# A change to a kernel

A Trainium2 kernel in raw Bass. Each change is traced through the code before it is run; then its result is given, and at the end why.

## The inputs

From the reference program:

~~~python
D_MODEL = 1024
BATCH = 1
SEQ = 1024
DEPTH = 1
HEAD = 64
RMS_EPS = 1e-6
A_WIDTH = D_MODEL
A_HEADS = A_WIDTH // HEAD
DECAY_LORA = 64
ICL_LORA = 64
GATE_LORA = 128
VRES_LORA = 32
A_COLS = 3 * A_WIDTH + DECAY_LORA + ICL_LORA + GATE_LORA
A_SPLITS = (A_WIDTH, 2 * A_WIDTH, 3 * A_WIDTH, 3 * A_WIDTH + DECAY_LORA, 3 * A_WIDTH + DECAY_LORA + ICL_LORA)
GN_EPS = 64e-5
DILATION_GROUPS = ((128, 1), (512, 4), (2048, 16))
B_HEADS_PER_GROUP = 4
B_HEADS = B_HEADS_PER_GROUP * len(DILATION_GROUPS)
B_WIDTH = B_HEADS * HEAD
B_OUT = B_HEADS_PER_GROUP * HEAD
B_COLS = 3 * B_WIDTH
DIL_BLOCK = 128
ROPE_THETA = 10000.0
C_WIDTH = D_MODEL
C_GROUPS = 8
C_CHUNK = 128
C_COLS = 2 * C_WIDTH
LN_EPS = 1e-5
N_BRANCHES = 3
GATE_COLS = N_BRANCHES * D_MODEL
IN_COLS = A_COLS + B_COLS + C_COLS + GATE_COLS
IN_SPLITS = (A_COLS, A_COLS + B_COLS, A_COLS + B_COLS + C_COLS)
N_GROUPS = 4
EXPERTS_PER_GROUP = 8
N_EXPERTS = N_GROUPS * EXPERTS_PER_GROUP
TOP_K = 2
~~~

The reference program's inputs, by name, type and shape:

~~~text
x: float32 [1, 1024, 1024]
norm_mix: float32 [1, 1024]
w_in: float32 [1, 1024, 10752]
mu_a: float32 [1, 3328]
w_decay0: float32 [1, 1024]
w_decay2: float32 [1, 64, 1024]
a0: float32 [1, 1024]
a2: float32 [1, 64, 1024]
g2: float32 [1, 128, 1024]
k_k: float32 [1, 1024]
k_a: float32 [1, 1024]
r_k: float32 [1, 16, 64]
lnx_w: float32 [1, 1024]
lnx_b: float32 [1, 1024]
vres_mu: float32 [0, 32]
vres_w1: float32 [0, 1024, 32]
vres_w2: float32 [0, 32, 1024]
vres_b: float32 [0, 1024]
sgu_ln_w: float32 [1, 1024]
sgu_ln_b: float32 [1, 1024]
sgu_ws: float32 [1, 8, 128, 128]
sgu_bs: float32 [1, 8, 128]
gate_b: float32 [1, 3, 1024]
w_pa: float32 [1, 1024, 1024]
w_pb: float32 [1, 256, 1024]
w_pc: float32 [1, 1024, 1024]
w_out: float32 [1, 1024, 1024]
norm_ffn: float32 [1, 1024]
router_grp: float32 [1, 1024, 4]
router_grp_b: float32 [1, 4]
router_exp: float32 [1, 1024, 32]
router_exp_b: float32 [1, 32]
moe_w1: float32 [1, 32, 1024, 512]
moe_w3: float32 [1, 32, 1024, 512]
moe_w2: float32 [1, 32, 512, 1024]
norm_final: float32 [1024]
~~~

## The kernel

This version passes the check below. Parts that the changes do not touch are left out, as marked.

~~~python
from contextlib import ExitStack
import concourse.bass as bass
from concourse import mybir
import numpy as np
F32 = mybir.dt.float32
I32 = mybir.dt.int32
U32 = mybir.dt.uint32
U8 = mybir.dt.uint8
ALU = mybir.AluOpType
ACT = mybir.ActivationFunctionType
AX = mybir.AxisListType
ds = bass.ds
P = 128
T = 1024
D = 1024
KT = D // P
NT = T // P
HALF = 512
# ... lines 19 to 33 left out
WIDE_UNITS = (*range(LEAD_UNITS), LAST_WINDOW, SIDE_UNITS - 1)
# ... lines 35 to 41 left out
B_WIDTH = 3 * B_OUT
# ... lines 43 to 59 left out
STATIC_HALVES = 2
STATIC = len(STATIC_EXPERTS)
# ... lines 62 to 75 left out
def unit_order():
# ... lines 77 to 84 left out
    first = [(tuple(range(STATIC_HALVES)), 0)] + [((r,), r - shared) for r in range(STATIC_HALVES, STATIC)]
# ... lines 86 to 91 left out
ROWS = {}
# ... lines 93 to 97 left out
N_ROWS = _n
# ... lines 99 to 147 left out
        self.sem, self.names, self.lead, self.seen = sem, names, lead, 0
# ... lines 149 to 154 left out
    def after(self, name, i=0):
        return (i + self.lead) * len(self.names) + self.names.index(name) + 1
class Kit:
    def __init__(self, nc, tag, ctx, cleared_later=None):
        self.nc, self.tag, self.ctx, self.cleared_later = nc, tag, ctx, cleared_later
    def sb(self, name, shape, dt=F32):
        return self.ctx.enter_context(self.nc.sbuf_tensor(f"{self.tag}_{name}", shape, dt))
    def ps(self, name, shape, dt=F32):
        return self.ctx.enter_context(self.nc.psum_tensor(f"{self.tag}_{name}", shape, dt))
    def sem(self, name):
        if self.cleared_later is not None:
            self.cleared_later.append(self.nc.alloc_semaphore(f"{self.tag}_{name}"))
            return self.cleared_later[-1]
        return self.ctx.enter_context(self.nc.semaphore(f"{self.tag}_{name}"))
    def steps(self, name, names, lead=1):
        return Steps(self.sem(name), names, lead)
# ... lines 171 to 266 left out
def phase_rwkv(nc, pp, x, table_rows, w_in, w_decay2, a2, g2, cd, hT, table, ident, ya_d, z_channel, z_token, blocks_g, blocks_t, blocks_n, w0, spare_w, w0_in, w1, w1_in, qkv_mm, TS):
    marks = []
    with ExitStack() as ctx:
# ... lines 270 to 296 left out
        G = k.sb("G", [P, M, 2, CH])
# ... lines 298 to 306 left out
        HK = KT // 2
        T1, T2, T3, T4 = (TS[:, i, :, :] for i in range(4))
# ... lines 309 to 348 left out
        first = ROWS["w_decay0"][0]
# ... lines 350 to 425 left out
        def corner(u, tile, lower):
            if u == FREE_TILES:
                return wt[tile][:, HK * lower:HK * lower + HK, :]
            return raw_of(u)[:, HK * lower:HK * lower + HK, tile * P:(tile + 1) * P]
# ... lines 430 to 477 left out
        spare = G[:, :, :, :].rearrange("p m a n -> p (m a n)")
# ... lines 479 to 551 left out
        def _(pe):
            def project(bank, w, h):
                for kt in range(KT):
                    mm = pe.matmul(pp[:, bank, :], w[:, kt, :], hT[:, kt, h * HALF:(h + 1) * HALF],
                                   start=kt == 0, stop=kt == KT - 1)
                return mm
# ... lines 558 to 562 left out
            B11, B21, B22 = hT[:, 0:HK, 0:HALF], hT[:, HK:KT, 0:HALF], hT[:, HK:KT, HALF:T]
            def factors(u, name):
                s1, s2, s3, s4 = sums_of(u)
# ... lines 566 to 968 left out
        def _(act):
            def pair_copy_to(p, name):
                product, dst = {"x": ("M2", half(kx, 0)), "e1": ("M6", half(kx, 1)), "e2": ("M7", half(r_of(p), 1)),
# ... lines 972 to 1207 left out
        def _(pool):
            def pair_weight_sums(p):
# ... lines 1210 to 1214 left out
                s1, s2, s4 = (pair_sum(i) for i in range(3))
# ... lines 1216 to 1240 left out
        def _(dve):
            dve.tensor_scalar(lom[:, :], table[:, mu + 24:mu + 26], -1.0, 1.0, ALU.mult, ALU.add).then_inc(lora_dve, 1)
            dve.tensor_scalar(omp[:, :], table[:, first:first + 8 * N_PAIR], -1.0, 1.0, ALU.mult, ALU.add).then_inc(omp_set, 1)
            B11, B12, B21, B22 = (hT[:, HK * lower:HK * lower + HK, h * HALF:(h + 1) * HALF] for lower in range(2) for h in range(2))
# ... lines 1245 to 1255 left out
            def pair_add(p, name):
                product, copy, dst = {"C11": ("M1", "x", half(kx, 0)), "C22": ("M5", "e2", half(r_of(p), 1)),
# ... lines 1258 to 1272 left out
            def side_sums(u, names=("S1", "S3", "S2", "S4")):
                s1, s2, s3, s4 = sums_of(u)
                if names[0] == "S1":
                    raw_landed(dve, u)
                    if u:
                        dve.wait_ge(side_mm, max(side_product(u - 1, n) for n in ("M5", "M6", "M3")) + 1 if u > 1 else 1)
# ... lines 1279 to 1288 left out
                        side_step(dve.tensor_tensor(s4, corner(u, 0, 1), s2, ALU.subtract), u, "S4")
            def side_add(u, name):
                dst, product, after = {"C11": ("x", "M2" if u in WIDE_UNITS else "M1", "x"), "F": ("e1", "M5", "e1"),
                                       "C22": ("e2", "M5", "e2"), "C12": ("e1", "M3", "e1")}[name]
                dve.wait_ge(side_mm, side_product(u, product) + 1)
# ... lines 1294 to 1358 left out
                dve.tensor_tensor(kx[:, :], kx[:, :], pinv[:, :], ALU.mult).then_inc(PV["kt"], 1)
# ... lines 1360 to 1399 left out
            def invert(p):
# ... lines 1401 to 1404 left out
                for i in range(1, GRID):
# ... lines 1406 to 1408 left out
                    if n:
                        dve.wait_ge(PV["step"], n)
                    dve.tensor_tensor(out, left, right, ALU.mult).then_inc(PV["step"], 1)
                    dve.wait_ge(PV["step"], n + 1)
                    dve.tensor_reduce(tb[:, i, 0:i], out, AX.X, ALU.add).then_inc(PV["step"], 1)
                    n += 2
                dve.wait_ge(PV["step"], n)
# ... lines 1416 to 1437 left out
            def gated(p):
                dve.wait_ge(PV["Yb"], p + 1)
                for h in range(2):
                    dve.wait_ge(PM["g"], 2 * p + h + 1)
                    dve.tensor_tensor(half(y_out, h), half(Y, h), pp[:, 5 + h if p + 1 < PAIRS else 3 * h, :], ALU.mult).then_inc(PV["Yg"], 1)
# ... lines 1443 to 1465 left out
            def chunks(p, g, other):
# ... lines 1467 to 1479 left out
                dve.wait_ge(PM["T4"], n + 1)
# ... lines 1481 to 1617 left out
def phase_qkv(nc, pp, w_in, w_pc, w0, w0_in, z_u, z_v, ws, bs, ln_w, ln_b, cd, hT, ident, QK, VS, yC, y_extra, rows, w1, w1_in, mm_done, token_sums):
    with ExitStack() as ctx:
# ... lines 1620 to 1623 left out
        HK = KT // 2
# ... lines 1625 to 1634 left out
        w_s = [k.sem(f"w_s{u}") for u in range(4)]
# ... lines 1636 to 1655 left out
        V = {n: k.sem(f"dve_{n}") for n in ("sin", "cos", "rot", "stats", "mean", "eps", "rstd", "norm", "w", "b", "bias", "out")}
        marks = {}
# ... lines 1658 to 1660 left out
        m1 = [free[:, (8 + u) * HALF:(9 + u) * HALF] for u in range(2)]
        T1, T2, T3, T4 = (token_sums[:, i, :, :] for i in range(4))
# ... lines 1663 to 1668 left out
        def product(q, name):
            return len(QKV_ORDER) * q + (QKV_ORDER if q else QKV_FIRST).index(name) + 1
        def bank(q, name):
            if (q, name) == (0, "M4"):
                return pp[:, QKV_BANKS, :]
            return pp[:, (len(QKV_ORDER) * q + QKV_ORDER.index(name)) % QKV_BANKS, :]
        def corner(n, lower):
            tile = tiles[n % 4] if n > 1 else (w0, w1)[n]
            return tile[:, HK * lower:HK * lower + HK, :]
        def columns(h):
            return slice(h * HALF, (h + 1) * HALF)
        def weights_landed(engine, n):
            if n > 1:
                engine.wait_ge(w_s[n % 4], 16 * (n // 4) + (16 if n % 4 > 1 else 0))
            else:
                engine.wait_ge((w0_in, w1_in)[n], 16)
        B11, B21, B22 = hT[:, 0:HK, columns(0)], hT[:, HK:KT, columns(0)], hT[:, HK:KT, columns(1)]
        @block.vector
        def _(dve):
# ... lines 1688 to 1692 left out
            def after(name):
                dve.wait_ge(sums, marks[name])
            def weight_sums(q):
                a, b = 2 * q, 2 * q + 1
                s1, s2, s3, s4 = Ss[q % 2]
                weights_landed(dve, a)
                weights_landed(dve, b)
                if q >= 2:
                    dve.wait_ge(mm_done, product(q - 2, "M7"))
# ... lines 1702 to 1707 left out
            def rotary(n):
# ... lines 1709 to 1712 left out
                dve.tensor_tensor(QK[:, n, :], QK[:, n, :], cos[:, :], ALU.mult).then_inc(V["cos"], 1)
                dve.wait_ge(V["sin"], n + 1)
                dve.wait_ge(V["cos"], n + 1)
                dve.tensor_tensor(QK[:, n, :], QK[:, n, :], t2[:, :], ALU.add).then_inc(V["rot"], 1)
# ... lines 1717 to 1752 left out
            for q in range(UNITS_QK):
                a, b, m = 2 * q, 2 * q + 1, m1[q % 2]
                dve.wait_ge(m1_s, q + 1)
                dve.wait_ge(mm_done, product(q, "M2"))
                op(dve.tensor_tensor(QK[:, a, columns(0)], m, bank(q, "M2"), ALU.add), f"C11{q}")
                if 1 <= q <= VB:
                    normalise(q - 1)
                dve.wait_ge(mm_done, product(q, "M6"))
                op(dve.tensor_tensor(QK[:, a, columns(1)], m, bank(q, "M6"), ALU.add), f"E1{q}")
# ... lines 1762 to 1765 left out
                dve.wait_ge(mm_done, product(q, "M7"))
                after(f"E1{q}")
                op(dve.tensor_tensor(QK[:, b, columns(0)], QK[:, a, columns(1)], bank(q, "M7"), ALU.add), f"E2{q}")
                op(dve.tensor_tensor(QK[:, a, columns(1)], QK[:, a, columns(1)], bank(q, "M5"), ALU.add), f"F{q}")
                after(f"E2{q}")
                op(dve.tensor_tensor(QK[:, b, columns(1)], QK[:, b, columns(0)], bank(q, "M5"), ALU.add), f"C22{q}")
                after(f"F{q}")
                op(dve.tensor_tensor(QK[:, a, columns(1)], QK[:, a, columns(1)], bank(q, "M3"), ALU.add), f"C12{q}")
                after(f"C22{q}")
                dve.wait_ge(mm_done, product(q, "M4"))
                op(dve.tensor_tensor(QK[:, b, columns(0)], QK[:, b, columns(0)], bank(q, "M4"), ALU.add), f"C21{q}")
# ... lines 1777 to 1786 left out
        def _(sp):
            def weights(n):
                sp.dma_start(tiles[n % 4], weight_columns(w_in, COL_B + n * P, P)).then_inc(w_s[n % 4], 16)
# ... lines 1790 to 1796 left out
            for dst, src in ((cos, "rope_cos"), (sin, "rope_sin"), (causal[:, :], "causal")):
                sp.dma_start(dst, cd[src]).then_inc(const_in, 16)
# ... lines 1799 to 1802 left out
            def swap(n):
                if n:
                    sp.wait_ge(V["rot"], n)
                for a in range(4):
                    b = a ^ 1
                    sp.dma_start(t2[32 * a:32 * a + 32, :], QK[32 * b:32 * b + 32, n, :]).then_inc(swapped, 16)
            for q in range(UNITS_QK):
                sp.wait_ge(sums, marks[f"C12{q}"])
                swap(2 * q)
                sp.wait_ge(mm_done, product(q, "M4"))
# ... lines 1813 to 1817 left out
                else:
                    for h in range(2):
                        sp.dma_start(yC[:, 4 * h:4 * h + 4, :], z_u[h * HALF:(h + 1) * HALF, :].rearrange("(k p) t -> p k t", p=P)).then_inc(u_in[h], 16)
# ... lines 1821 to 1823 left out
            sp.dma_start(w0, weight_columns(w_pc, 0, P)).then_inc(w0_in, 16)
# ... lines 1825 to 1835 left out
            sp.wait_ge(w0_in, 32)
# ... lines 1837 to 1841 left out
        def _(pe):
            def multiply(q, name, left, right):
                n = len(QKV_ORDER) * q + QKV_ORDER.index(name) - QKV_BANKS
                if n >= 0 and (q, name) != (0, "M4"):
                    read = QKV_LAST_READ[QKV_ORDER[n % len(QKV_ORDER)]]
                    if read == "M1" or n == QKV_BANKS:
                        pe.wait_ge(m1_s, n // len(QKV_ORDER) + 1)
                    else:
                        pe.wait_ge(sums, marks[f"{read}{n // len(QKV_ORDER)}"])
                for c in range(HK):
                    mm = pe.matmul(bank(q, name), left[:, c, :], right[:, c, :], start=c == 0, stop=c == HK - 1)
                mm.then_inc(mm_done, 1)
# ... lines 1854 to 1877 left out
            for q in range(UNITS_QK):
                a, b = 2 * q, 2 * q + 1
                s1, s2, s3, s4 = Ss[q % 2]
# ... lines 1881 to 1897 left out
                pe.wait_ge(sums, marks[f"S4{q}"])
# ... lines 1899 to 1908 left out
        def _(act):
# ... lines 1910 to 1912 left out
            def gelu_channel(kt):
                act.wait_ge(u_in[kt // 4], 16)
                act.activation(yC[:, kt, :], yC[:, kt, :], ACT.Gelu).then_inc(u_act, 1)
# ... lines 1916 to 1918 left out
            for q in range(UNITS_QK):
                act.wait_ge(mm_done, product(q, "M1"))
                if q >= 2:
                    act.wait_ge(sums, marks[f"E1{q - 2}"])
                act.activation(m1[q % 2], bank(q, "M1"), ACT.Copy).then_inc(m1_s, 1)
# ... lines 1924 to 1926 left out
            for n in range(24):
                act.wait_ge(values_mm, n + 1)
                name = ("M2", "M6", "M7", "M5", "M3", "M4")[n % QKV_BANKS]
                act.activation(VS[:, n, :], bank(UNITS_QK - 1, name)[:, 0:B_OUT], ACT.Copy).then_inc(values_out, 1)
# ... lines 1931 to 1952 left out
OUT_W = B_OUT + 2 * B_GROUP_HEADS
def attention_tiles():
    tiles = []
# ... lines 1956 to 1962 stand in the diff
        TILES = attention_tiles()
        ROUNDS = len(TILES) // 2
        QUARTERS = 4 * 2 * KT
# ... lines 1966 to 1972 left out
        wp = [k.sb(f"wp{u}", [P, KT, P]) for u in range(2)]
        cw = k.sb("cw", [P, 3, NT, H])
        cm = k.sb("cm", [P, 3, NT, H])
# ... lines 1976 to 1982 stand in the diff
        wp_in = [k.sem(f"wp_in{u}") for u in range(2)]
        gate_in = [k.sem(f"gate_in{h}") for h in range(2)]
        gate_ok = k.sem("gate_ok")
        ya_in = k.sem("ya_in")
        pc_mm = k.sem("pc_mm")
        pc_out = k.sem("pc_out")
        S = k.sem("scores")
# ... lines 1990 to 1992 left out
        V = {n: k.sem(f"dve_{n}") for n in ("mask", "max", "m", "neg", "rden", "O")}
# ... lines 1994 to 2025 left out
        def _(sp):
            sp.dma_start(mask_two[:, :], cd["mask_two"]).then_inc(const_in, 16)
            sp.dma_start(mask_pair[:, :], cd["mask_pair"]).then_inc(const_in, 16)
            def weights(kt):
                sp.dma_start(wp[kt % 2][:, :, :], weight_columns(w_pc, kt * P, P)).then_inc(wp_in[kt % 2], 16)
            weights(1)
            weights(2)
            for h in range(2):
                sp.dma_start(mT[:, 4 * h:4 * h + 4, :], z_gate[h * HALF:(h + 1) * HALF, :].rearrange("(k p) t -> p k t", p=P)).then_inc(gate_in[h], 16)
            loaded = 3
            for r in range(ROUNDS):
# ... lines 2037 to 2041 left out
                if 2 <= r < 6:
                    part = slice(2 * (r - 2), 2 * (r - 1))
                    sp.dma_start(yA[:, part, :], ya_d.rearrange("(k p) t -> p k t", p=P)[:, part, :]).then_inc(ya_in, 16)
# ... lines 2045 to 2050 left out
            for g in range(3):
                sp.dma_start(cb[:, g, :, :], scratch[g].rearrange("(n p) c -> p n c", p=P)).then_inc(back, 16)
# ... lines 2053 to 2056 left out
            sp.dma_start(wp0[:, 0:KT, :], weight_columns(w_pa, 0, P)).then_inc(wp0_in, 16)
            sp.dma_start(wp0[:, KT:, :], weight_columns(w_pb, 0, P)).then_inc(wp0_in, 16)
            sp.wait_ge(ya_in, 64)
            sp.wait_ge(wp0_in, 32)
        @block.tensor
        def _(pe):
            def quarters():
                for n in range(2 * KT):
                    kt, h = n // 2, n % 2
                    for quarter in range(4):
                        if quarter == 0:
                            if h == 0 and kt:
                                pe.wait_ge(wp_in[kt % 2], 16 * ((kt + 1) // 2))
                            elif h == 0:
                                pe.wait_ge(w0_in, 32)
                            if n >= 4:
                                pe.wait_ge(pc_out, n - 3)
# ... lines 2074 to 2083 left out
            for r in range(ROUNDS):
# ... lines 2085 to 2096 left out
                for u, n, group, j, windows, blk in pair(r):
                    pe.wait_ge(A["e"], H * n + H)
                    for h in range(H):
                        for wi in range(windows):
                            mm = pe.transpose(score_tile(u, h, wi),
                                              sm[u][:, h, wi * P:(wi + 1) * P], ident[:, :])
                    mm.then_inc(PT, 1)
                fill(TURNS)
                for u, n, group, j, windows, blk in pair(r):
                    pe.wait_ge(A["PT"], n + 1)
                    for h in range(H):
                        for wi in range(windows):
                            mm = pe.matmul(pp[:, 2 * u, h * HEAD:(h + 1) * HEAD], sm[u][:, h, wi * P:(wi + 1) * P],
                                           VS[:, value_tile(group, j, wi, windows, blk), h * HEAD:(h + 1) * HEAD],
# ... lines 2111 to 2116 stand in the diff
                    mm = pe.transpose(pp[:, c * 2 + n // 4, (n % 4) * P:(n % 4 + 1) * P],
                                      yt[:, n, c * P:(c + 1) * P], ident[:, :])
            mm.then_inc(CM, 1)
        @block.scalar
        def _(act):
            def queries(r):
                for u, n, group, j, windows, blk in pair(r):
                    if r:
                        act.wait_ge(S, n - 1)
                    src = moving_tokens(QK[:, group * 2:group * 2 + 2, :], group, j, blk)
                    act.activation(q[u][:, :, :], src.rearrange("p a r l -> p a (r l)"), ACT.Copy).then_inc(A["q"], 1)
            def gate(kt):
                act.wait_ge(gate_in[kt // 4], 16)
                act.activation(mT[:, kt, :], mT[:, kt, :], ACT.Sigmoid, bias=table[:, gate_c + kt:gate_c + kt + 1]).then_inc(gate_ok, 1)
# ... lines 2131 to 2154 left out
        def _(dve):
            dve.wait_ge(const_in, 32)
            def channel_gate(n):
# ... lines 2158 to 2161 left out
                dve.tensor_tensor(dst, pp[:, 4 + n % 4, :], dst, ALU.mult).then_inc(pc_out, 1)
# ... lines 2163 to 2197 left out
            step = [0]
            def link(ins):
                step[0] += 1
                ins.then_inc(CV, 1)
                dve.wait_ge(CV, step[0])
# ... lines 2203 to 2220 left out
                link(dve.tensor_tensor(outputs(g), outputs(g), cw[:, g, :, :].unsqueeze(3).to_broadcast([P, NT, H, HEAD]),
                                       ALU.mult))
            link(dve.tensor_tensor(yt, cb[:, 0, :, 0:B_OUT], cb[:, 1, :, 0:B_OUT], ALU.add))
# ... lines 2224 to 2233 stand in the diff
        HK = KT // 2
        zg = [k.sb(f"zg{u}", [P, 2, T]) for u in range(2)]
        wp = [wp0] + [k.sb(f"wp{u}", [P, KT + 2, P]) for u in range(1, 4)]
        T1, T2, T3, T4 = (spare[:, i // 2, (i % 2) * HK * HALF:(i % 2 + 1) * HK * HALF].rearrange("p (k n) -> p k n", k=HK) for i in range(4))
# ... lines 2238 to 2257 stand in the diff
            return slice(h * HALF, (h + 1) * HALF)
        B11, B12, B21, B22 = (yA[:, HK * lower:HK * lower + HK, columns(h)] for lower in range(2) for h in range(2))
        @block.vector
        def _(dve):
# ... lines 2262 to 2266 left out
            def after(name):
                dve.wait_ge(V, marks[name])
            def weight_sums(q):
                a, b = 2 * q, 2 * q + 1
                s1, s2, s3, s4 = Ss[q % 2]
                dve.wait_ge(w_s[a % 4], 32 * (a // 4) + 32)
                dve.wait_ge(w_s[b % 4], 32 * (b // 4) + 32)
                if q >= 2:
                    dve.wait_ge(mm_done, product(q - 2, "M7"))
                op(dve.tensor_tensor(s1, corner(b, 0), corner(b, 1), ALU.add), f"S1{q}")
                op(dve.tensor_tensor(s3, corner(a, 0), corner(b, 0), ALU.subtract), f"S3{q}")
                after(f"S1{q}")
                op(dve.tensor_tensor(s2, s1, corner(a, 0), ALU.subtract), f"S2{q}")
                after(f"S2{q}")
                op(dve.tensor_tensor(s4, corner(a, 1), s2, ALU.subtract), f"S4{q}")
            def gated(x, kt, h, b, name):
                dve.wait_ge(gates, 2 * kt + b + 1)
# ... lines 2284 to 2289 stand in the diff
                dve.wait_ge(gates, 2 * kt + b + 1)
                if ("pr", b) in marks:
                    dve.wait_ge(V, marks["pr", b])
                op(dve.tensor_tensor(pr[b], bank, zg[kt % 2][:, b, columns(h)], ALU.mult), f"mult{name}")
                after(f"mult{name}")
                dst = mT[:, kt, columns(h)]
                if (kt, h) in marks:
# ... lines 2297 to 2303 stand in the diff
            op(dve.tensor_tensor(T2, B22, T1, ALU.subtract), "T2")
            op(dve.tensor_tensor(T3, B22, B12, ALU.subtract), "T3")
            after("T2")
            op(dve.tensor_tensor(T4, B21, T2, ALU.subtract), "T4")
            for q in range(Q):
                u, a, b = q % 2, 2 * q, 2 * q + 1
                dve.wait_ge(m1_s, q + 1)
                dve.wait_ge(mm_done, product(q, "M2"))
                if q >= 2:
                    after(f"addC21{q - 2}")
                op(dve.tensor_tensor(e3[u], m1[u], bank(q, "M2"), ALU.add), f"C11{q}")
                after(f"C11{q}")
                gated(e3[u], a, 0, 0, f"C11{q}")
                dve.wait_ge(mm_done, product(q, "M6"))
                if q >= 2:
                    after(f"addC12{q - 2}")
# ... lines 2320 to 2325 stand in the diff
                op(dve.tensor_tensor(e3[u], e1[u], bank(q, "M7"), ALU.add), f"E2{q}")
                after(f"E2{q}")
                op(dve.tensor_tensor(e1[u], e1[u], bank(q, "M5"), ALU.add), f"F{q}")
                op(dve.tensor_tensor(m1[u], e3[u], bank(q, "M5"), ALU.add), f"C22{q}")
                after(f"F{q}")
                op(dve.tensor_tensor(e1[u], e1[u], bank(q, "M3"), ALU.add), f"C12{q}")
                after(f"C22{q}")
# ... lines 2333 to 2348 stand in the diff
                for kt in (2 * q, 2 * q + 1):
                    u = kt % 4
                    if q >= 2:
                        sp.wait_ge(mm_done, product(q - 2, "PB3"))
                    if kt:
                        sp.dma_start(wp[u][:, 0:KT, :], weight_columns(w_pa, kt * P, P)).then_inc(w_s[u], 16)
                        sp.dma_start(wp[u][:, KT:, :], weight_columns(w_pb, kt * P, P)).then_inc(w_s[u], 16)
            def gates_in(q):
                for u in range(2):
                    if q:
                        sp.wait_ge(V, marks[f"multPB{2 * u + 1}{q - 1}"])
                    src = z_gates[0:2 * D, :].rearrange("(b k p) t -> p b k t", b=2, p=P)[:, :, 2 * q + u, :]
# ... lines 2361 to 2364 left out
            sp.dma_start(wo, w_out.rearrange("(k p) n -> p k n", p=P)).then_inc(wo_in, 16)
            for q in range(1, Q):
                gates_in(q)
                if q + 1 < Q:
                    weights(q + 1)
            sp.wait_ge(wo_in, 16)
        @block.tensor
        def _(pe):
# ... lines 2373 to 2379 stand in the diff
                for c in range(HK):
                    mm = pe.matmul(out, left[:, c, :], right[:, c, :], start=c == 0, stop=c == HK - 1)
                mm.then_inc(mm_done, 1)
            def branch_b(q, n):
                kt, h = 2 * q + n // 2, n % 2
                out = claim(q, f"PB{n}")
                for c in range(2):
                    mm = pe.matmul(out, wp[kt % 4][:, KT + c, :], yB[:, c, columns(h)], start=c == 0, stop=c == 1)
                mm.then_inc(mm_done, 1)
# ... lines 2389 to 2403 stand in the diff
                multiply(q, "M7", s3, T3)
# ... lines 2405 to 2414 stand in the diff
                act.wait_ge(g_s[kt % 2], 16 * (kt // 2) + 16)
                for b in range(2):
                    col = gate_b + b * KT + kt
                    act.activation(zg[kt % 2][:, b, :], zg[kt % 2][:, b, :], ACT.Sigmoid, bias=table[:, col:col + 1]).then_inc(gates, 1)
            for q in range(Q):
                act.wait_ge(mm_done, product(q, "M1"))
                if q >= 2:
                    act.wait_ge(V, marks[f"addC22{q - 2}"])
                act.activation(m1[q % 2], bank(q, "M1"), ACT.Copy).then_inc(m1_s, 1)
                sigmoids(2 * q)
                sigmoids(2 * q + 1)
def phase_out(nc, x, wr_g, wr_e, rb_g, rb_e, norm_ffn, cd, mT, wo, wo_in, free, ident, x2_d, h2_d, nf,
              slot_u, wts, unit_i, extra_i, tok_u, moe):
    with ExitStack() as ctx:
        k = Kit(nc, "out", ctx)
# ... lines 2430 to 2451 left out
        pp = moe["pp"]
# ... lines 2453 to 2461 left out
        first = k.sem("first")
        C = moe["routed"]
        A = k.steps("act", ["squares", "root"], 2)
        V = k.steps("dve", ["x2", "mean", "rstd", "h2", "hb", "logits"], 2)
        block = ctx.enter_context(nc.Block())
        marks, step = moe["marks"], moe["step"]
# ... lines 2468 to 2476 left out
        def _(dve):
            V.start(dve)
            def link(ins, name=None):
# ... lines 2480 to 2482 left out
                dve.wait_ge(C, step[0])
# ... lines 2484 to 2504 left out
            def residual(t):
# ... lines 2506 to 2508 left out
                dve.tensor_tensor(xt[u], bank2(2 * u), xt[u], ALU.add).then_inc(V.mark("x2"), 1)
                dve.wait_ge(A.sem, A.after("squares", t))
                dve.tensor_scalar(st[u][:, 1:2], st[u][:, 0:1], 1.0 / D, RMS_EPS, ALU.mult, ALU.add).then_inc(V.mark("mean"), 1)
# ... lines 2512 to 2546 left out
            dve.wait_ge(first, 1)
            link(dve.tensor_copy(tok_u[:, 0:2], pp[:, 0:2, 0:1].rearrange("p b o -> p (b o)")), "first")
        @block.sync
        def _(sp):
# ... lines 2551 to 2558 left out
            for name in ROUTE_TABLES:
                sp.dma_start(cst[name][:, :], cd[name]).then_inc(in_s, 16)
            for t in range(NT):
                u = t % 2
                rows = slice(t * P, t * P + P)
                sp.wait_ge(V.sem, V.after("x2", t))
# ... lines 2565 to 2573 left out
                sp.wait_ge(h2_out[u], 16 * NT // 2)
        @block.gpsimd
        def _(pool):
            pool.memset(wr[:, :, :], 0.0).then_inc(cleared, 1)
# ... lines 2578 to 2584 stand in the diff
                                   wo[:, kt, h * HALF:(h + 1) * HALF], start=kt == 0, stop=kt == KT - 1)
                return mm
            def turn(t):
                pe.wait_ge(V.sem, V.after("h2", t))
                pe.wait_ge(V.sem, V.after("hb", t - 1))
                for kt in range(KT):
                    mm = pe.transpose(bank2(4)[:, kt * P:(kt + 1) * P], h2[t % 2][:, kt * P:(kt + 1) * P], ident[:, :])
# ... lines 2592 to 2607 left out
            def early(ts):
                for t in ts:
                    for b, name, hot in ((0, "halves", halves_at[:, t, :, :].rearrange("p h n -> p (h n)")), (1, "whole", whole_at[:, t, :])):
                        pe.wait_ge(C, marks[f"{name}{t}"])
# ... lines 2612 to 2619 stand in the diff
                if t >= 1:
                    logit(t - 1)
                project(t, 1, range(3, KT)).then_inc(proj, 1)
                if t >= 2:
# ... lines 2624 to 2637 left out
            early(range(NT - 1, NT)).then_inc(first, 1)
        @block.scalar
        def _(act):
            A.start(act)
            for t in range(NT):
                u = t % 2
                act.wait_ge(V.sem, V.after("x2", t))
# ... lines 2645 to 2663 left out
def phase_experts(nc, moe, w_d, h2_d, y_d, x2_d, x2, nf, ident, tok_u, unit_i, extra_i, slot_u, wts, norm_final, out, spare):
    with ExitStack() as ctx:
# ... lines 2666 to 2674 left out
        pp = moe["pp"]
# ... lines 2676 to 2689 left out
        C, marks, step = moe["routed"], moe["marks"], moe["step"]
        ids_set, placed, ranked, exps = (k.sem(n) for n in ("ids_set", "placed", "ranked", "exps"))
        xg, x_s, ring, w_s = moe["xg"], moe["x_s"], moe["ring"], moe["w_s"]
# ... lines 2693 to 2705 left out
        V = k.steps("more_dve", ["xT", "hid"], 2)
        Q = k.steps("more_pool", ["ix"], 2)
# ... lines 2708 to 2743 left out
        def _(dve):
# ... lines 2745 to 2750 left out
            def link(ins, name=None):
# ... lines 2752 to 2754 left out
                dve.wait_ge(C, step[0])
# ... lines 2756 to 2836 left out
            for n in range(N + 1):
# ... lines 2838 to 2850 left out
                if n == 0:
# ... lines 2852 to 2854 left out
                    for i, t in enumerate(PE_TILES):
                        for j in range(2):
                            dve.tensor_scalar(diag[i][j], ident[:, :], wts[:, j, t:t + 1], None, ALU.mult).then_inc(spread, 1)
# ... lines 2858 to 2874 left out
            def normalise(t):
# ... lines 2876 to 2879 left out
                dve.scalar_tensor_tensor(out=x2[:, t, :], in0=total, scalar=st[:, t, 3:4], in1=gain, op0=ALU.mult, op1=ALU.mult).then_inc(scaled, 1)
# ... lines 2881 to 2895 left out
        def _(sp):
# ... lines 2897 to 2900 left out
            for i, (w, r) in enumerate(loads):
# ... lines 2902 to 2907 left out
                sp.dma_start(dst, w_d[w][ds(e, 1), :, :].rearrange("a (p k) n -> p (a k) n", p=P)).then_inc(w_s[i % RING], 16)
            for s in X2_SLOTS:
                last_use(sp, s)
            sp.dma_start(x2[:, :, :], x2_d.rearrange("(t p) n -> p t n", p=P)).then_inc(x2_in, 16)
# ... lines 2912 to 2923 left out
            for t in range(NT):
                sp.wait_ge(scaled, t + 1)
                sp.dma_start(out[t * P:(t + 1) * P, :], x2[:, t, :]).then_inc(stored, 16)
            sp.wait_ge(stored, 16 * NT)
        @block.gpsimd
        def _(pool):
# ... lines 2930 to 2942 left out
            def body(i):
                pool.wait_ge(M.sem, M.after("turn", i - 1))
                pool.tensor_copy(ix[:, :], tok_u[:, ds(i + UNITS, 1)]).then_inc(Q.mark("ix"), 1)
                pool.wait_ge(Q.sem, Q.after("ix", i))
# ... lines 2947 to 2960 left out
        def _(pe):
# ... lines 2962 to 2999 left out
            def spin(n):
                pe.wait_ge(w_s[0], 16)
# ... lines 3002 to 3011 left out
            pe.matmul(rank_pp, moe["ones"][0:E, :], above[0:E, :], start=True, stop=True).then_inc(ranked, 1)
# ... lines 3013 to 3074 left out
        def _(act):
# ... lines 3076 to 3106 left out
            for t in range(NT):
                if t in PE_TILES:
                    act.wait_ge(summed, PE_TILES.index(t) + 1)
# ... lines 3110 to 3113 left out
                total = bank2(summed_bank(t)) if t in PE_TILES else x2[:, t, :]
                act.activation(junk, total, ACT.Square, accum_out=st[:, t, 0:1]).then_inc(squares, 1)
                act.wait_ge(squares, t + 1)
                act.activation(st[:, t, 2:3], st[:, t, 0:1], ACT.Sqrt, bias=st[:, t, 1:2], scale=1.0 / D).then_inc(roots, 1)
def program(nc, d, c, out):
    with ExitStack() as ctx:
        k = Kit(nc, "main", ctx)
        ident = k.sb("ident", [P, P])
        table = k.sb("table", [P, N_ROWS])
# ... lines 3123 to 3128 left out
        with ExitStack() as mixers:
            k = Kit(nc, "mix", mixers)
            hT = k.sb("hT", [P, KT, T])
            wp0, wp0_in, w0_in = k.sb("wp0", [P, KT + 2, P]), k.sem("wp0_in"), k.sem("w0_in")
# ... lines 3133 to 3140 stand in the diff
            with ExitStack() as attention:
                ka = Kit(nc, "att", attention)
                QK = ka.sb("QK", [P, 2 * B_WIDTH // P, T])
# ... lines 3144 to 3152 stand in the diff
                ring = [own_ring[:, s, :] for s in range(RING - 6)]
                ring += [yC[:, 4 * s:4 * s + 4, :].rearrange("p k n -> p (k n)") for s in range(2)]
                ring += [mT[:, 4 * s:4 * s + 4, :].rearrange("p k n -> p (k n)") for s in range(2)]
# ... lines 3156 to 3162 stand in the diff
                moe["lists"] = {name: kw.sb(name, [P, ROUTE_TABLES[name]])
                                for name in ("extra_ids", "expert_ids", "thresholds", "block_start", "slot_back", "token_ids", "ones", "rank_key", "rank_col")}
# ... lines 3165 to 3171 stand in the diff
                def fetch(engine, i):
                    w, rank = expert_loads()[0][i]
                    assert rank < STATIC
                    dst = ring[i].rearrange("p (k n) -> p k n", k=KT if w != "w2" else FF // P)
                    engine.dma_start(dst, w_d[w][STATIC_EXPERTS[rank]].rearrange("(p k) n -> p k n", p=P)).then_inc(moe["w_s"][i], 16)
                moe["fetch"] = fetch
                phase_out(nc, d["x"], d["router_grp"], d["router_exp"], d["router_grp_b"], d["router_exp_b"], d["norm_ffn"], c,
                          mT, wo, wo_in, yAB, ident, d["x2"], d["h2"], nf, slot_u, wts, unit_i, extra_i, tok_u, moe)
                phase_experts(nc, moe, w_d, d["h2"], d["y"], d["x2"], mT, nf, ident, tok_u, unit_i, extra_i, slot_u, wts, d["norm_final"], out,
                              yAB[:, PAIRS:, :])
def kernel(**inputs):
# ... lines 3183 to 3192 left out
    d["x"] = give("x", inputs["x"].reshape(T, D))
# ... lines 3194 to 3209 left out
~~~

## The check

Each version is built for the chip and then run in the instruction-level simulator with its race detector on. The run must end, and the outputs must be finite and agree with the reference within bounds. A version can fail by a data race, a semaphore race, a deadlock, NaN or inf, wrong values, a read of memory that it has not written, or a refusal by the build. The simulator fills memory that was never written with NaN and refuses most reads of bytes that still belong to an earlier tile.

## Change 1, to the kernel above

~~~diff
--- before.py
+++ after.py
@@ -1956,7 +1956,7 @@
     for group, first, count, windows, blk in SEGMENTS:
         tiles += [(group, first + i, windows, blk) for i in range(max(count, 1))]
     return tiles
-def phase_attend(nc, cd, scratch, z_gate, w_pc, ya_d, QK, VS, ident, table, yA, yB, yC, mT, w_pa, w_pb, wp0, wp0_in, w0_in):
+def phase_attend(nc, pp, cd, scratch, z_gate, w_pc, ya_d, QK, VS, ident, table, yA, yB, yC, mT, w_pa, w_pb, wp0, wp0_in, w0_in, merge_mm):
     with ExitStack() as ctx:
         k = Kit(nc, "attn", ctx)
         H = B_GROUP_HEADS
@@ -1976,7 +1976,6 @@
         flat = QK[:, :, :].rearrange("p a t -> p (a t)")
         cb = flat[:, 0:3 * NT * OUT_W].rearrange("p (g n c) -> p g n c", g=3, n=NT)
         yt = flat[:, 3 * NT * OUT_W:3 * NT * OUT_W + NT * B_OUT].rearrange("p (n c) -> p n c", n=NT)
-        pp = k.ps("pp", [P, 8, HALF])
         const_in = k.sem("const_in")
         stored = [k.sem(f"stored{u}") for u in range(2)]
         back = k.sem("back")
@@ -2111,6 +2110,12 @@
                                            start=wi == 0, stop=wi == windows - 1)
                     mm.then_inc(PV, 1)
             fill(QUARTERS - ROUNDS * (SCORES + TURNS))
+            pe.wait_ge(wp0_in, 32)
+            pe.wait_ge(ya_in, 64)
+            pe.wait_ge(pc_out, 2 * KT - 3)
+            for c in range(KT // 2):
+                mm = pe.matmul(pp[:, MERGE_BANK, :], wp0[:, c, :], yA[:, c, 0:HALF], start=c == 0, stop=c == KT // 2 - 1)
+            mm.then_inc(merge_mm, 1)
             pe.wait_ge(CV, 13)
             for n in range(NT):
                 for c in range(2):
@@ -2224,10 +2229,13 @@
             link(dve.tensor_tensor(yt, yt, cb[:, 2, :, 0:B_OUT], ALU.add))
             for n in rest[2:]:
                 channel_gate(n)
+MERGE_BANK = 4
+MERGE_START = ("M1", "M2", "M5", "M6", "M3", "M7", "PB0", "PB1", "M4", "PB2", "PB3")
+MERGE_END = ("M1", "M5", "M2", "M6", "PB0", "PB1", "PB2", "PB3", "M7", "M3", "M4")
 MERGE_ORDER = ("M1", "M5", "M2", "M6", "M3", "M7", "PB0", "PB1", "M4", "PB2", "PB3")
 LAST_READ = {"M1": "C11", "M5": "C22", "M2": "C11", "M6": "E1", "M3": "C12", "M7": "E2", "PB0": "multPB0", "PB1": "multPB1", "M4": "C21",
              "PB2": "multPB2", "PB3": "multPB3"}
-def phase_merge(nc, z_gates, w_pa, w_pb, yA, yB, table, mT, w_out, wo, wo_in, wp0, wp0_in, spare):
+def phase_merge(nc, pp, z_gates, w_pa, w_pb, yA, yB, table, mT, w_out, wo, wo_in, wp0, wp0_in, spare, mm_done):
     with ExitStack() as ctx:
         k = Kit(nc, "merge", ctx)
         Q = KT // 2
@@ -2238,20 +2246,20 @@
         Ss = [[spare[:, 2, (4 * u + i) * HALF:(4 * u + i + 1) * HALF].rearrange("p (k n) -> p k n", k=HK) for i in range(4)] for u in range(2)]
         m1, e1, e3 = ([spare[:, 3, (2 * i + u) * HALF:(2 * i + u + 1) * HALF] for u in range(2)] for i in range(3))
         pr = [spare[:, 3, (6 + b) * HALF:(7 + b) * HALF] for b in range(2)]
-        pp = k.ps("pp", [P, 8, HALF])
         w_s = [wp0_in] + [k.sem(f"w_s{u}") for u in range(1, 4)]
         g_s = [k.sem(f"g_s{u}") for u in range(2)]
-        mm_done = k.sem("products")
         gates = k.sem("gates")
         m1_s = k.sem("m1_copied")
         V = k.sem("dve")
         block = ctx.enter_context(nc.Block())
         gate_b = ROWS["gate_b"][0]
         marks = {}
+        def order(q):
+            return MERGE_END if q == Q - 1 else MERGE_START if q == 0 else MERGE_ORDER
         def product(q, name):
-            return len(MERGE_ORDER) * q + MERGE_ORDER.index(name) + 1
+            return len(MERGE_ORDER) * q + order(q).index(name) + 1
         def bank(q, name):
-            return pp[:, (product(q, name) - 1) % 8, :]
+            return pp[:, (product(q, name) - 1 + MERGE_BANK) % 8, :]
         def corner(kt, lower):
             return wp[kt % 4][:, HK * lower:HK * lower + HK, :]
         def columns(h):
@@ -2284,6 +2292,8 @@
                 op(dve.tensor_tensor(x, x, zg[kt % 2][:, b, columns(h)], ALU.mult), f"mult{name}")
                 after(f"mult{name}")
                 dst = mT[:, kt, columns(h)]
+                if (kt, h) in marks:
+                    dve.wait_ge(V, marks[kt, h])
                 op(dve.tensor_tensor(dst, dst, x, ALU.add), f"add{name}")
                 marks[kt, h] = marks[f"add{name}"]
             def gated_bank(bank, kt, h, b, name):
@@ -2297,7 +2307,10 @@
                     dve.wait_ge(V, marks[kt, h])
                 op(dve.tensor_tensor(dst, dst, pr[b], ALU.add), f"add{name}")
                 marks["pr", b] = marks[kt, h] = marks[f"add{name}"]
-            dve.wait_ge(w_s[0], 32)
+            def branch_b(q, ns):
+                for n in ns:
+                    dve.wait_ge(mm_done, product(q, f"PB{n}"))
+                    gated_bank(bank(q, f"PB{n}"), 2 * q + n // 2, n % 2, 1, f"PB{n}{q}")
             op(dve.tensor_tensor(T1, B12, B11, ALU.subtract), "T1")
             weight_sums(0)
             after("T1")
@@ -2320,6 +2333,8 @@
                 op(dve.tensor_tensor(e1[u], m1[u], bank(q, "M6"), ALU.add), f"E1{q}")
                 if q + 1 < Q:
                     weight_sums(q + 1)
+                else:
+                    branch_b(q, range(4))
                 dve.wait_ge(mm_done, product(q, "M7"))
                 after(f"E1{q}")
                 after(f"addC11{q}")
@@ -2333,16 +2348,14 @@
                 gated(m1[u], b, 1, 0, f"C22{q}")
                 after(f"C12{q}")
                 gated(e1[u], a, 1, 0, f"C12{q}")
-                for n in range(2):
-                    dve.wait_ge(mm_done, product(q, f"PB{n}"))
-                    gated_bank(bank(q, f"PB{n}"), a, n, 1, f"PB{n}{q}")
+                if q + 1 < Q:
+                    branch_b(q, range(2))
                 dve.wait_ge(mm_done, product(q, "M4"))
                 op(dve.tensor_tensor(e3[u], e3[u], bank(q, "M4"), ALU.add), f"C21{q}")
                 after(f"C21{q}")
                 gated(e3[u], b, 0, 0, f"C21{q}")
-                for n in range(2, 4):
-                    dve.wait_ge(mm_done, product(q, f"PB{n}"))
-                    gated_bank(bank(q, f"PB{n}"), b, n - 2, 1, f"PB{n}{q}")
+                if q + 1 < Q:
+                    branch_b(q, range(2, 4))
         @block.sync
         def _(sp):
             def weights(q):
@@ -2373,7 +2386,8 @@
             def claim(q, name):
                 n = product(q, name) - 1 - 8
                 if n >= 0:
-                    pe.wait_ge(V, marks[LAST_READ[MERGE_ORDER[n % len(MERGE_ORDER)]] + str(n // len(MERGE_ORDER))])
+                    q_then = n // len(MERGE_ORDER)
+                    pe.wait_ge(V, marks[LAST_READ[order(q_then)[n % len(MERGE_ORDER)]] + str(q_then)])
                 return bank(q, name)
             def multiply(q, name, left, right):
                 out = claim(q, name)
@@ -2389,15 +2403,28 @@
             for q in range(Q):
                 a, b = 2 * q, 2 * q + 1
                 s1, s2, s3, s4 = Ss[q % 2]
-                pe.wait_ge(w_s[a % 4], 32 * (a // 4) + 32)
-                multiply(q, "M1", corner(a, 0), B11)
+                if q:
+                    pe.wait_ge(w_s[a % 4], 32 * (a // 4) + 32)
+                    multiply(q, "M1", corner(a, 0), B11)
+                else:
+                    multiply(q, "M2", corner(a, 1), B21)
                 pe.wait_ge(V, marks[f"S1{q}"])
                 pe.wait_ge(V, marks["T1"])
                 multiply(q, "M5", s1, T1)
-                multiply(q, "M2", corner(a, 1), B21)
+                if q:
+                    multiply(q, "M2", corner(a, 1), B21)
                 pe.wait_ge(V, marks[f"S2{q}"])
                 pe.wait_ge(V, marks["T2"])
                 multiply(q, "M6", s2, T2)
+                pe.wait_ge(w_s[b % 4], 32 * (b // 4) + 32)
+                if q == Q - 1:
+                    for n in range(4):
+                        branch_b(q, n)
+                    multiply(q, "M7", s3, T3)
+                    pe.wait_ge(V, marks[f"S4{q}"])
+                    multiply(q, "M3", s4, B22)
+                    multiply(q, "M4", corner(b, 1), T4)
+                    continue
                 pe.wait_ge(V, marks[f"S4{q}"])
                 multiply(q, "M3", s4, B22)
                 pe.wait_ge(V, marks["T3"])
@@ -2405,10 +2432,13 @@
                 branch_b(q, 0)
                 branch_b(q, 1)
                 pe.wait_ge(V, marks["T4"])
-                pe.wait_ge(w_s[b % 4], 32 * (b // 4) + 32)
                 multiply(q, "M4", corner(b, 1), T4)
                 branch_b(q, 2)
                 branch_b(q, 3)
+            pe.wait_ge(wo_in, 16)
+            pe.wait_ge(V, marks[KT - 2, 0])
+            for kt in range(KT - 1):
+                pe.matmul(pp[:, 0, :], mT[:, kt, 0:P], wo[:, kt, 0:HALF], start=kt == 0, stop=False)
         @block.scalar
         def _(act):
             def sigmoids(kt):
@@ -2578,7 +2608,6 @@
             pool.memset(rb[:, :], NEG).then_inc(cleared, 1)
         @block.tensor
         def _(pe):
-            pe.wait_ge(wo_in, 16)
             def project(t, h, kts):
                 for kt in kts:
                     mm = pe.matmul(pp[:, 2 * (t % 2) + h, :], mT[:, kt, t * P:(t + 1) * P],
@@ -2612,8 +2641,9 @@
                         mm = pe.matmul(first_pp[b], hot, cst["token_ids"][:, t:t + 1], start=t == 0, stop=t == NT - 1)
                 return mm
             for t in range(NT):
-                pe.wait_ge(V.sem, V.after("x2", t - 2))
-                project(t, 0, range(KT))
+                if t >= 2:
+                    pe.wait_ge(V.sem, V.after("x2", t - 2))
+                project(t, 0, range(0 if t else KT - 1, KT))
                 if t >= 1:
                     turn(t - 1)
                 project(t, 1, range(3))
@@ -3133,8 +3163,7 @@
             w1, w1_in, qkv_mm = k.sb("w1", [P, KT, P]), k.sem("w1_in"), k.sem("qkv_products")
             yC = k.sb("yC", [P, C_WIDTH // P, T])
             token_sums = yC[:, :, :].rearrange("p a n -> p (a n)").rearrange("p (i k n) -> p i k n", i=4, n=HALF)
-            banks = ExitStack()
-            pp = Kit(nc, "first", banks).ps("pp", [P, 8, HALF])
+            pp, merge_mm = k.ps("pp", [P, 8, HALF]), k.sem("merge_products")
             phase_rwkv(nc, pp, d["x"], d["rows"], d["w_in"], d["w_decay2"], d["a2"], d["g2"], c, hT, table, ident, d["ya"],
                        d["z_channel"], d["z_token"], d["blocks_g"], d["blocks_t"], d["blocks_n"], wp0[:, 0:KT, :], wp0[:, KT:, :], w0_in, w1, w1_in, qkv_mm, token_sums)
             yAB = k.sb("yAB", [P, PAIRS + B_OUT // P, T])
@@ -3144,9 +3173,8 @@
                 VS = ka.sb("VS", [P, 24, B_OUT])
                 phase_qkv(nc, pp, d["w_in"], d["w_pc"], wp0[:, 0:KT, :], w0_in, d["z_channel"][3 * D:, :], d["z_token"], d["sgu_ws"], d["sgu_bs"], d["sgu_ln_w"], d["sgu_ln_b"],
                           c, hT, ident, QK, VS, yC, d["y"][UNITS * SLOTS:, :], yAB, w1, w1_in, qkv_mm, token_sums)
-                banks.close()
                 mT, yA, yB = hT, yAB[:, 0:PAIRS, :], yAB[:, PAIRS:, :]
-                phase_attend(nc, c, d["attn"], d["z_channel"][2 * D:3 * D, :], d["w_pc"], d["ya"], QK, VS, ident, table, yA, yB, yC, mT, d["w_pa"], d["w_pb"], wp0, wp0_in, w0_in)
+                phase_attend(nc, pp, c, d["attn"], d["z_channel"][2 * D:3 * D, :], d["w_pc"], d["ya"], QK, VS, ident, table, yA, yB, yC, mT, d["w_pa"], d["w_pb"], wp0, wp0_in, w0_in, merge_mm)
             with ExitStack() as weights:
                 kw = Kit(nc, "moe", weights)
                 own_ring = kw.sb("ring", [P, RING - 6, KT * FF])
@@ -3156,7 +3184,7 @@
                 ring += [yAB[:, 4 * s:4 * s + 4, :].rearrange("p k n -> p (k n)") for s in range(2)]
                 wo = yC[:, :, :]
                 wo_in = kw.sem("wo_in")
-                phase_merge(nc, d["z_channel"], d["w_pa"], d["w_pb"], yA, yB, table, mT, d["w_out"], wo, wo_in, wp0, wp0_in, own_ring[:, 0:4, :])
+                phase_merge(nc, pp, d["z_channel"], d["w_pa"], d["w_pb"], yA, yB, table, mT, d["w_out"], wo, wo_in, wp0, wp0_in, own_ring[:, 0:4, :], merge_mm)
                 w_d = {"w1": d["moe_w1"], "w3": d["moe_w3"], "w2": d["moe_w2"]}
                 moe = {"ring": ring, "extra_i": extra_i, "w_s": [kw.sem(f"w_s{s}") for s in range(RING)],
                        "x_s": [kw.sem(f"x_s{u}") for u in range(2)], "xg": [w1[:, :, :].rearrange("p k n -> p (k n)"), kw.sb("xg1", [P, D])[:, :]]}
@@ -3165,7 +3193,7 @@
                 moe["ones"] = moe["lists"]["ones"]
                 moe["LG"], moe["g8"], moe["e8"] = (kw.sb(name, [P, NT, n]) for name, n in (("LG", 40), ("g8", 8), ("e8", 8)))
                 moe["chosen"] = kw.sb("chosen", [P, 3, NT, N_EXPERTS])
-                moe["pp"], moe["routed"], moe["marks"], moe["step"] = kw.ps("pp", [P, 8, HALF]), kw.sem("routed"), {}, [0]
+                moe["pp"], moe["routed"], moe["marks"], moe["step"] = pp, kw.sem("routed"), {}, [0]
                 moe["pos"] = moe["pp"][:, 7, 0:NT * N_EXPERTS].rearrange("p (t e) -> p t e", t=NT)
                 moe["tot_col"] = moe["pp"][0:N_EXPERTS, 2, 0:N_EXPERTS]
                 moe["tot"] = moe["pp"][:, 4, HALF - N_EXPERTS:HALF]
~~~

### Trace

1. The hunks in order.
 - attend signature: takes `pp` and `merge_mm`.
 - attend: its own `k.ps("pp")` is gone.
 - attend PE: after `fill`, four matmuls of `wp0[:, 0:4]` by `yA[:, 0:4, 0:HALF]` go into bank `MERGE_BANK` = 4, incrementing `merge_mm`.
 - merge tables: `MERGE_START`, `MERGE_END`; signature takes `pp`, `mm_done`.
 - merge setup: own `pp` and `products` removed; `order(q)`; banks shifted by 4.
 - `gated`: new wait on `marks[kt, h]`.
 - DVE: the early `w_s[0]` wait is removed; `branch_b` helper added; in the last q the PB products are consumed after E1, in other q after C12 and C21 as before.
 - PE `claim` uses `order(q_then)`; PE order differs at q=0 and q=Q-1; seven `mT` by `wo` matmuls go into bank 0 at the end.
 - phase_out: `wo_in` wait removed, t=0 h=0 starts at kt=7, `x2` wait only for t>=2.
 - program: one `pp` and `merge_mm` in the "mix" kit, `banks.close()` removed, `moe["pp"] = pp`.

2. PSUM space. Could the shared `pp` overflow? It is [128, 8, 512] fp32, 16 KiB per partition, all 8 banks. The attend, merge and moe allocations are all removed, so one tensor remains. It fits exactly.

3. Early M1. Does it compute what `bank(0, "M1")` should hold? `corner(0, 0)` is `wp0[:, 0:4]` and B11 is `yA[:, 0:4, 0:512]`; the operands match. `product(0, "M1")` = 1, bank (0+4)%8 = 4, and `merge_mm` is 1. ACT's wait for 1 in merge is met by that increment.

4. Is bank 4 free then? Channel products use `pp[:, 4 + n % 4, :]`, so bank 4 has n = 0, 4, 8, 12. The wait `pc_out >= 2*KT-3` = 13 covers n=12. Products 13 to 15 sit in banks 5 to 7. The later transposes use `c * 2 + n // 4`, banks 0 to 3. The printed DVE gates follow the `yt` links, and those need DMA data, not the PE transposes. The SP lines just before the wp0 loads (2053 to 2056) are left out, so what they wait on is not shown. The operands are covered by `wp0_in >= 32` (two DMAs) and `ya_in >= 64` (four DMAs, r = 2..5).

5. q=0 in merge. PE issues M2, M5, M6, M3, M7, PB0, PB1, M4, PB2, PB3 after the early M1. That equals `MERGE_START`, so M2 raises `mm_done` to 2 and M5 to 3. The missing PE wait on `w_s[0]` is replaced by the wait for 32 in attend on the same engine; DVE's removed one is repeated in `weight_sums(0)`. `w_s[1]` is waited before M3 now, earlier than M4, and covers PB2 and PB3.

6. Claims at q=0 and q=1. Index g uses bank (g+4)%8, and g-8 is the earlier user. g=8 (M4) waits for index 0, M1, C110. g=10 (PB3) waits for index 2, now M5 under `MERGE_START`, C220. g=11 (M1 of q=1) waits for index 3, M6, E10. `order(q_then)` picks the right table.

7. Middle trip q=2, order M1, M5, M2, M6, M3, M7, PB0, PB1, M4, PB2, PB3. DVE waits for M7 and then reads M7, M5 and M3. M3 is index 4 and M7 index 5, so the M7 count implies M3 is complete; the Trainium skill's TensorE page says matmuls complete in program order. That implied order is what covers the M3 read.

8. Last trip q=3, base 33. PE issues M1, M5, M2, M6, PB0 to PB3, M7, M3, M4, equal to `MERGE_END`. Could a claim deadlock? PB0 g=37 waits on g=29, index 7 of q=2, `multPB12`, issued before q=3. M7 g=41 waits on g=33, C113. M3 g=42 waits on g=34, index 1, M5, so `marks["C223"]`. M4 g=43 waits on g=35, M2, C113. DVE needs M6, PB0 to PB3 and M7 before C22, none of which waits on C22. No cycle.

9. Is s3 ready for M7, which now precedes the S4 wait? DVE issues S1, S3, S2, S4, each adding one to V; M6 already waited for the S2 count, which includes S3. T3 was waited for at q=0.

10. Does DVE still know M3 is done at q=3? The consecutive lines are:
 `dve.wait_ge(mm_done, product(q, "M7"))`, `after(E1)`, `after(addC11)`, then E2, `after(E2)`, F, C22, `after(F)`, and
 `op(dve.tensor_tensor(e1[u], e1[u], bank(q, "M3"), ALU.add), f"C12{q}")`.
 No line is omitted between them. `product(3, "M7")` = 33+8+1 = 42; `product(3, "M3")` = 43. The earlier waits are for PB3 (41) and less. The wait for M4 (44) comes only after C12. Nothing makes C12 wait for 43.

11. Does PE's side close it? M3 at g=42 uses bank (42+4)%8 = 6, the bank of M5 (g=34, 38%8 = 6). Its claim waits for C223. C12 is issued right behind C22 and waits only for F, so DVE goes on to read bank 6 as PE is just released by C22 to write it over four matmuls. C12 and the M3 matmuls touch the same bank and quadrants with no semaphore between them. The PSUM page of the Trainium skill makes TensorE write against VectorE read of one bank a collision with wrong data. The read would also tend to return M5's old sum, giving a wrong C12. The edge is missing on every schedule.

12. Remaining places. The new `gated` wait orders C11, C12 and the rest behind PB adds on the same `mT` half. The tail matmuls wait for `marks[6, 0]`, PB0's add at q=3, which follows E13, the last reader of bank 0 (g=36, M6). `mT[:, 0..6, 0:128]` lies in half 0, whose adds for kt 0 to 6 come no later. phase_out then adds kt=7 with `start` false into bank 2*0+0 = 0 and closes the group. The `wo_in` wait moved before the first `wo` read.

13. Weighing. The build has no evident refusal and no cycle appears in the printed lines. The certain fault is the lost implied order: moving M7 ahead of M3 in `MERGE_END` leaves C12 of q=3 reading bank 6 unordered with PE's M3. The race detector should report it before wrong values are compared.

Verdict before the run: it fails with a data race (chance of passing: 4 in 100).

### Result

The version failed with a data race.

~~~text
PsumBankConflict: PSUM bank conflict (core 0): PE WRITE(mix_pp) and the earlier DVE READ(mix_pp) both use PSUM bank 6, partitions 0-31, and nothing orders them: the earlier instruction is DVE instruction #1697 and engine PE is only synchronized with DVE instructions through #1696.
Prior Instruction I-14528 : DVE TensorTensor wait:S[merge_dve]>=103 out=[dt.float32@moe_ring_set+13824:[[16384, 128], [1, 512]]] in=[dt.float32@moe_ring_set+13824:[[16384, 128], [1, 512]], dt.float32@mix_pp_set+3072:[[4096, 128], [1, 512]]] op=AluOpType.add  update:S[merge_dve]++1
Current Instruction I-14787 :  PE Matmult wait:S[merge_dve]>=104 out=[dt.float32@mix_pp_set+3072:[[4096, 128], [1, 512]]] in=[dt.float32@mix_yAB_set+4608:[[10240, 128], [1, 512]], dt.float32@moe_ring_set+11776:[[16384, 128], [1, 128]]] start_tensor_calc=True stop_tensor_calc=False tile_size=(128, 128) tile_position=(0, 0) 
~~~

## Trying a fix

Steps 10 and 11 already found this fault. `merge_dve` 103 is F at q=3 and 104 is C22. DVE #1697 is C12 reading bank 6 (offset 3072), and PE I-14787 is M3. A repair can supply DVE's missing wait for M3's product.

~~~diff
--- before.py
+++ after.py
@@ -2344,4 +2344,5 @@
                 op(dve.tensor_tensor(m1[u], e3[u], bank(q, "M5"), ALU.add), f"C22{q}")
                 after(f"F{q}")
+                dve.wait_ge(mm_done, product(q, "M3"))
                 op(dve.tensor_tensor(e1[u], e1[u], bank(q, "M3"), ALU.add), f"C12{q}")
                 after(f"C22{q}")
~~~

At q=3, C12 now waits for product 43. M3 itself waits only for C22, count 104, which DVE issues before that wait, so no cycle forms. In earlier trips M7 already implies M3, and no `V` count moves. The run had reached M3 of the last trip, so earlier code held. What remains untested is M4, the tail group left open in bank 0, its closing in `phase_out`, and omitted lines there. Chance of passing: 88 in 100.

The patched version passed the check.

The pass confirms that the missing wait for M3 was the whole fault in the simulator; the patched version was not run on a chip. The wait cures it, and in the earlier trips it adds no ordering, because M7's count already implies M3. At q=3 it also orders more than C12: the gating of C22, issued behind C12, now stands behind M3 too, so that overlap is given up. No hunk was tested alone.

## Why change 1 failed

The message and the PSUM page of the Trainium skill carry the rule: two engines in one bank and quadrant need an ordering. In `MERGE_ORDER` M3 precedes M7, so `dve.wait_ge(mm_done, product(q, "M7"))` covered C12's read of M3 before the change. `MERGE_END` took that cover away.

By that page, accesses that overlap in time raise the collision error (status 1004) and the read mostly gets wrong data. C12 may also add M5's old sum (not run).

The trace in hindsight. The trace's forecast was right. Step 10 decided it, with 42 against 43, and step 11 named bank 6 and the missing edge, as the message confirms.

Step 12 is false in "orders C11, C12 and the rest behind PB adds": C11 is the first add to its `mT` half, so `if (kt, h) in marks` emits no wait for it; at q=3 only C22, C12 and C21 come behind PB adds.

The pass of the patched version, which keeps the early M1 and the bank 0 tail matmuls as the change wrote them, supports steps 3 to 5 and what step 12 says of the tail matmuls, in the simulator. Step 4 noted SP waits in left-out lines, and the verdict did not rest on them.

To carry over. When a change reorders products counted on one semaphore, recompute for each reader which count its last wait asks for. A read covered only because its product was issued before the awaited one loses its edge when the two swap.
